# A change to a kernel

A Trainium2 kernel in Tile. Each change is traced through the code before it is run; then its result is given, and at the end why.

## The inputs

From the reference program:

~~~python
D_MODEL = 1024
BATCH = 1
SEQ = 1024
DEPTH = 1
CHUNK = 64
SUB = 16
N_SUB = CHUNK // SUB
EPS = 1e-6
A_HEADS = 8
A_DK = 128
A_KEY = A_HEADS * A_DK
A_DV = D_MODEL // A_HEADS
B_HEADS = 4
B_KEY = D_MODEL // 2
B_DK = B_KEY // B_HEADS
B_DV = D_MODEL // B_HEADS
B_RANK = 16
B_GATE_NORM = 16.0
C_HEADS = 8
C_DK = 128
C_KEY = C_HEADS * C_DK
C_DV = D_MODEL // C_HEADS
C_CONV = 4
C_QKV = 2 * C_KEY + D_MODEL
D_FF = 4 * D_MODEL
N_BRANCH = 3
SPLITS = (A_KEY, A_KEY, D_MODEL, D_MODEL,
          B_KEY, B_KEY, D_MODEL, B_RANK, D_MODEL,
          C_QKV, C_HEADS, C_HEADS, D_MODEL,
          N_BRANCH * D_MODEL)
N_IN = 2 * A_KEY + 2 * D_MODEL + 2 * B_KEY + 2 * D_MODEL + B_RANK + C_QKV + 2 * C_HEADS + D_MODEL + N_BRANCH * D_MODEL
kernel_name = 'hybrid_hgrn2_gla_gdn_encoder'
_first_inputs = setup_inputs
_narrow_inputs = setup_inputs
~~~

The reference program's inputs, by name, type and shape:

~~~text
x: float32 [1, 1024, 1024]
ln_mix_pre: float32 [1, 1024]
ln_mix_post: float32 [1, 1024]
ln_mlp_pre: float32 [1, 1024]
ln_mlp_post: float32 [1, 1024]
w_in: float32 [1, 1024, 14368]
hgrn_lb_logits: float32 [1, 1024]
gla_w_gk: float32 [1, 16, 512]
gla_b_gk: float32 [1, 512]
gdn_conv: float32 [1, 4, 3072]
gdn_a_log: float32 [1, 8]
gdn_dt_bias: float32 [1, 8]
hgrn_onorm: float32 [1, 128]
gla_onorm: float32 [1, 256]
gdn_onorm: float32 [1, 128]
w_out: float32 [1, 1024, 1024]
w_up: float32 [1, 1024, 4096]
w_down: float32 [1, 4096, 1024]
~~~

## The kernel

This version passes the check below. Parts that the changes do not touch are left out, as marked.

~~~python
from contextlib import ExitStack
import numpy as np
import concourse.bass as bass
import concourse.tile as tile
from concourse import mybir
from concourse._compat import with_exitstack
F32 = mybir.dt.float32
F32R = mybir.dt.float32r
I32 = mybir.dt.int32
AF = mybir.ActivationFunctionType
ALU = mybir.AluOpType
AX = mybir.AxisListType
PSUM = bass.MemoryType.PSUM
DRAM = bass.MemoryType.DRAM
P = 128
T = 1024
D = 1024
NK = 8
EPS = 1e-6
DK = 128
SLOT = 516
BIG = 1028
NEG = -1e30
LEVELS = (0, 1, 2, 4, 8, 16)
WTILES, UTILES, UIN, DEPTH, PLAIN = 26, 10, 6, 5, 3
OFF = {}
_o = 0
for _n, _w in (("aq", 1024), ("af", 1024), ("av", 1024), ("ag", 1024), ("bq", 512), ("bk", 512), ("bv", 1024),
# ... lines 29 to 32 left out
def _cols(name, start, n):
    return (OFF[name] + start, n)
# ... lines 35 to 51 left out
def layout(inputs):
    f = {k: np.asarray(v) for k, v in inputs.items()}
    w, up = f["w_in"][0], f["w_up"][0]
    def tiled(m):
        k, n = m.shape
        return np.ascontiguousarray(m.reshape(k // P, P, n).transpose(1, 0, 2))
    def take(segs):
        return tiled(np.concatenate([w[:, s:s + n] for s, n in segs], axis=1))
    def percol(v):
        return np.ascontiguousarray(v.reshape(-1, P).T)
    def rows(v):
        return np.ascontiguousarray(np.broadcast_to(v.reshape(1, -1), (P, v.size)))
    i = np.arange(P)
# ... lines 65 to 81 left out
        "wout": np.stack([tiled(f["w_out"][0][:, c:c + 512]) for c in (0, 512)]),
# ... lines 83 to 96 left out
class Pipe:
    def __init__(self, ctx, tc, a, out):
        self.tc, self.nc, self.a, self.out = tc, tc.nc, a, out
        pool = lambda name, bufs=1, **k: ctx.enter_context(tc.tile_pool(name=name, bufs=bufs, **k))
        self.const = pool("const")
        self.hold = ExitStack()
        self.hp = self.hold.enter_context(tc.tile_pool(name="h", bufs=1, side="right"))
        self.dram = pool("scratch", space=DRAM)
        self.psum = ctx.enter_context(ExitStack())
        self.banks = ExitStack()
        self.pj = self.banks.enter_context(tc.tile_pool(name="pj", bufs=5, space=PSUM))
        self.mx = self.banks.enter_context(tc.tile_pool(name="mx", bufs=3, space=PSUM))
        self.n = 0
        self.ahead = 300
        self.evac = 80
    def name(self, s):
        self.n += 1
        return f"{s}_{self.n}"
    def scratch(self, s, shape):
        return self.dram.tile(list(shape), F32, name=self.name(s))
    def bank(self, s="mx"):
        return self.mx.tile([P, 512], F32, name=self.name(s), tag="mx")
    def pbank(self):
        return self.pj.tile([P, 512], F32, name=self.name("pj"), tag="pj")
    def m(self, s):
        return self.mp.tile([P, SLOT], F32, name=self.name(s), tag="m")
    def c(self, s):
        return self.cp.tile([P, 512], F32, name=self.name(s), tag="c")
    def e(self, s):
        return self.ep.tile([P, 512], F32, name=self.name(s), tag="e")
    def big(self, s, dt=F32, n=1024):
        return self.wp.tile([P, BIG], dt, name=self.name(s), tag="w")[:, :n]
    def w4(self, s, dt=F32):
        return self.big(s, dt)
    def tiny(self, s, n):
        return self.tp.tile([P, 64], F32, name=self.name(s), tag="tiny")[:, :n]
    def split(self, raw, hi, lo):
        return self.nc.scalar.copy(hi, raw), self.nc.vector.tensor_tensor(lo, raw, hi, ALU.subtract)
    def load_w(self, src, nk, width, late=None):
        with self.tc.high_priority(offset=self.ahead):
            return self._load_w(src, nk, width, late)
    def _load_w(self, src, nk, width, late):
        per = 1024 // width
        out = []
        for c in range(0, nk, per):
# ... lines 142 to 145 left out
            hi, lo = (pool.tile([P, BIG], F32R, name=self.name(n), tag="w")[:, :m * width] for n in ("whi", "wlo"))
# ... lines 147 to 149 left out
        return out
    def product(self, bank, stat, mov, close=True, opened=False, more=False):
        n = len(stat)
        def mm(x, y, first, last):
            self.nc.tensor.matmul(bank, x, y, start=first and not (opened or more), stop=last and close, skip_group_check=more)
        for k in range(n):
            (sh, sl), (mh, ml) = stat[k], mov[k]
            mm(sh, mh, k == 0, False)
            mm(sh, ml, False, False)
            mm(sl, mh, False, k == n - 1)
    def rsqrt(self, x, n):
        v = self.nc.vector
        y, t = self.tiny("rs_y", n), self.tiny("rs_t", n)
        v.tensor_scalar(y.bitcast(I32), x.bitcast(I32), 1, None, ALU.logical_shift_right)
        v.tensor_scalar(y.bitcast(I32), y.bitcast(I32), -1.0, float(0x5F3759DF), ALU.mult, ALU.add)
        v.tensor_scalar(x, x, -0.5, None, ALU.mult)
        for i in range(3):
            v.tensor_tensor(t, y, y, ALU.mult)
            v.tensor_tensor(t, t, x, ALU.mult)
            v.scalar_tensor_tensor(x if i == 2 else y, t, 1.5, y, ALU.add, ALU.mult)
    def soon(self):
        return self.tc.high_priority(offset=self.evac)
    def rstd(self, ms, eps):
        v = self.nc.vector
        y, t, h = self.tiny("rq_y", 1), self.tiny("rq_t", 1), self.tiny("rq_h", 1)
        self.nc.scalar.activation(y, ms, AF.Sqrt, bias=eps)
        v.tensor_scalar(h, ms, eps, -0.5, ALU.add, ALU.mult)
        v.reciprocal(y, y)
        v.tensor_tensor(t, y, y, ALU.mult)
        v.tensor_tensor(t, t, h, ALU.mult)
        v.scalar_tensor_tensor(h, t, 1.5, y, ALU.add, ALU.mult)
        return h
def load_consts(p):
    nc, c, a = p.nc, p.const, p.a
    cs = c.tile([P, 5, P], F32, name="cs")
    nc.sync.dma_start(cs, a["consts"])
    p.ident, p.tri, p.neg, p.ones = (cs[:, i, :] for i in range(4))
    p.fold = cs[:, 4, 0:64]
    p.lnpre = c.tile([P, 8], F32, name="lnpre")
    nc.sync.dma_start(p.lnpre, a["lnpre"])
def load_more(p):
    nc, c, a = p.nc, p.const, p.a
    mk = c.tile([P, 6, 64], F32, name="mk")
    nc.sync.dma_start(mk, a["masks"])
    p.masks = mk.bitcast(I32)
    for n, w in (("onorm", 512), ("lbl", 8), ("bgk", 4), ("alog", 8), ("dtb", 8)):
        t = c.tile([P, w], F32, name=n)
        nc.sync.dma_start(t, a[n])
        setattr(p, n, t)
    p.conv = c.tile([P, 24, 4], F32, name="conv")
    nc.sync.dma_start(p.conv, a["conv"])
    nc.vector.tensor_scalar(p.onorm, p.onorm, 0.5, None, ALU.mult)
def lower_bound(p):
    nc, v = p.nc, p.nc.vector
    mx, e, lb, om = (p.const.tile([P, 8], F32, name=n) for n in ("lb_mx", "lb_e", "lb", "lb_om"))
    v.tensor_copy(mx, p.lbl)
    v.tensor_tensor(e, p.lbl, mx, ALU.subtract)
    nc.scalar.activation(e, e, AF.Exp)
    v.reciprocal(mx, e)
    v.tensor_tensor(e, e, mx, ALU.mult)
    v.tensor_tensor(lb, e, e, ALU.subtract)
    v.tensor_scalar(lb, lb, 0.0, 1.0, ALU.max, ALU.min)
    v.tensor_scalar(om, lb, -1.0, 1.0, ALU.mult, ALU.add)
    p.lb, p.om = lb, om
def stage_in(p):
    nc, v = p.nc, p.nc.vector
    hi = p.hp.tile([P, NK, T], F32R, name="hT_hi", tag="hi")
    lo = p.hp.tile([P, NK, T], F32R, name="hT_lo", tag="lo")
    p.h = (hi, lo)
    def front(t):
        xs = []
        for j in range(2):
            xt = p.stage.tile([P, D], F32, name=p.name("x_in"), tag="x_in", bufs=4)
# ... lines 223 to 228 left out
        for xt in xs:
            junk, ms = p.stage.tile([P, D], F32, name=p.name("junk"), tag="junk"), p.tiny("ms_x", 1)
# ... lines 231 to 234 left out
    def back(t, xs):
        dst = slice(t * P, (t + 2) * P)
        for k0 in range(0, NK, 2):
            b = p.bank("xT")
            for i in range(2):
                for j in range(2):
                    o = (2 * i + j) * P
                    nc.tensor.transpose(b[:, o:o + P], xs[j][:, (k0 + i) * P:(k0 + i + 1) * P], p.ident)
            for i in range(2):
                k, s = k0 + i, b[:, 2 * i * P:2 * (i + 1) * P]
                nc.scalar.activation(hi[:, k, dst], s, AF.Identity, scale=p.lnpre[:, k:k + 1])
                v.scalar_tensor_tensor(lo[:, k, dst], s, p.lnpre[:, k:k + 1], hi[:, k, dst], ALU.mult, ALU.subtract)
# ... lines 247 to 249 left out
        ahead = front(t + 2) if t < 6 else None
# ... lines 251 to 253 left out
def h_moving(p, half):
    s = slice(half * 512, half * 512 + 512)
    return [(p.h[0][:, k, s], p.h[1][:, k, s]) for k in range(NK)]
def h_stationary(p, t):
    s = slice(t * P, (t + 1) * P)
    return [(p.h[0][:, k, s], p.h[1][:, k, s]) for k in range(NK)]
def channel(w, j):
    return [(hi[:, j * P:(j + 1) * P], lo[:, j * P:(j + 1) * P]) for hi, lo in w]
def bc(ap, shape):
    return ap.broadcast_to(list(shape))
def small_part(p):
# ... lines 265 to 276 left out
    p.beta = p.const.tile([P, 64], F32, name="beta")
    act.activation(p.beta.rearrange("p (h c) -> p h c", h=8), cab[:, :, 1, :].rearrange("p c h -> p h c"), AF.Sigmoid)
    fb = []
    def decay_exp(heads):
        for hd in heads:
            for half in range(2):
                b = p.bank("fb")
                nc.tensor.matmul(b, wgk[:, hd * P:(hd + 1) * P], sm[half], start=True, stop=True)
                x, t = p.e("fbx"), p.m("fbt")[:, :512]
                act.activation(x, b, AF.Identity, bias=p.bgk[:, hd:hd + 1])
                act.activation(t, x, AF.Abs)
                act.activation(t, t, AF.Exp, scale=-1.0)
                fb.append((hd, half, x, t))
    def decay_log():
        for _, _, x, t in fb:
            act.activation(t, t, AF.Ln, bias=1.0)
            v.scalar_tensor_tensor(x, x, 0.0, t, ALU.min, ALU.subtract)
    def decay_end():
        for hd, half, x, t in fb:
            act.activation(x, x, AF.Exp, scale=1.0 / 16.0)
            p.fbd[hd, half] = p.scratch("fb", [P, 512])
            nc.scalar.dma_start(p.fbd[hd, half], x)
        fb.clear()
# ... lines 300 to 318 left out
    keep = lambda n, s=64: p.const.tile([P, s], F32, name=n)
# ... lines 320 to 360 left out
def projected(p, w):
    def run(half):
        b = p.pbank()
        p.product(b, w, h_moving(p, half))
        return b
    return run
# ... lines 367 to 390 left out
def solve_part(p):
    nc, v = p.nc, p.nc.vector
    keep = lambda n, s=64: p.const.tile([P, s], F32, name=n)
    def turn(x, dst):
        w = p.m("turn")[:, :P]
        v.memset(w, 0.0)
        for a in (0, 64):
            v.tensor_copy(w[a:a + 64, a:a + 64], x[a:a + 64, :])
        b = p.bank("turn")
        nc.tensor.matmul(b[:, 0:64], w, p.fold, start=True, stop=True)
        v.tensor_copy(dst, b[:, 0:64])
    p.early.close()
    yp = p.early.enter_context(p.tc.tile_pool(name="solve", bufs=1, reuse_waits="tile"))
    sv = yp.tile([P, 64, 64], F32, name="sv", tag="y16")
    for i in range(4):
        nc.sync.dma_start(sv[:, 16 * i:16 * i + 16, :], p.dgd[:, 16 * i:16 * i + 16, :])
    diag = sv.rearrange("p j i -> p (j i)")[:, 0:4096:65]
    rows, brows = p.tiny("rows", 64), p.tiny("brows", 64)
    turn(p.beta, brows)
    v.tensor_scalar(rows, diag, EPS, None, ALU.add)
    p.rsqrt(rows, 64)
    v.scalar_tensor_tensor(brows, brows, -1.0, rows, ALU.mult, ALU.mult)
    turn(rows, p.rk)
    p.nrb, p.skbe, p.skd = keep("nrb"), keep("skbe"), keep("skd")
    v.scalar_tensor_tensor(p.nrb, p.rk, -1.0, p.beta, ALU.mult, ALU.mult)
    v.tensor_tensor(p.skbe, p.nrb, p.ebcol, ALU.mult)
    v.tensor_tensor(p.skd, p.rk, p.ekd, ALU.mult)
    yield
    v.tensor_tensor(sv, sv, bc(brows.unsqueeze(1), [P, 64, 64]), ALU.mult)
    yield
    v.tensor_tensor(sv, sv, bc(rows.unsqueeze(2), [P, 64, 64]), ALU.mult)
    v.memset(diag, 1.0)
    yield
    for j in range(1, 63):
        n = 63 - j
        lim = 512 // n
        for c0 in range(0, j, lim):
            m = min(lim, j - c0)
            t3 = yp.tile([P, 512], F32, name=p.name("sv_t"), tag="sv_t", bufs=2)[:, :m * n].rearrange("p (c i) -> p c i", c=m)
            v.tensor_tensor(t3, bc(sv[:, j, j + 1:64].unsqueeze(1), [P, m, n]),
                            bc(sv[:, c0:c0 + m, j:j + 1], [P, m, n]), ALU.mult)
            v.tensor_tensor(sv[:, c0:c0 + m, j + 1:64], sv[:, c0:c0 + m, j + 1:64], t3, ALU.add)
        yield
    p.zsd = p.scratch("zs", [P, 64, 64])
    nc.sync.dma_start(p.zsd, sv)
    p.xsd = p.scratch("xs", [64, 64, 64])
    for i0 in range(0, 64, 8):
        xt = p.m("xt")[0:64, :512].rearrange("p (i j) -> p i j", i=8)
        v.tensor_copy(xt, sv[0:64].rearrange("p j i -> p i j")[:, i0:i0 + 8, :])
        nc.sync.dma_start(p.xsd[:, i0:i0 + 8, :], xt)
    yield
def blocks(t, h):
    return t.rearrange("p (n two h) -> p n two h", two=2, h=h)
def linear_attention(p, q, qx, k, f, v_at, dv, o_out, ss_out):
    nc, v, act, mm = p.nc, p.nc.vector, p.nc.scalar, p.nc.tensor.matmul
    at = p.big("at")
# ... lines 447 to 451 left out
    def put(lev, h, data, c=slice(0, 8)):
        dst = at.rearrange("p (c n two h) -> p c n two h", c=8, two=2, h=h)
        dst = dst[:, c, :, 0 if lev == 0 else 1, :]
        n = 64 // h
        mask = bc(p.masks[:, lev, :].rearrange("p (n h) -> p n h", h=h).unsqueeze(1), [P, c.stop - c.start, n, h])
        v.copy_predicated(dst, mask, data.rearrange("p c (n h) -> p c n h", h=h))
    def update(h):
        fb, qb, kb = blocks(f, h), blocks(q, h), blocks(k, h)
        n = 512 // h
        first, second = fb[:, :, 0, h - 1:h], fb[:, :, 1, h - 1:h]
        v.tensor_tensor(qb[:, :, 1, :], qb[:, :, 1, :], bc(first, [P, n, h]), ALU.mult)
        v.tensor_tensor(kb[:, :, 0, :], kb[:, :, 0, :], bc(second, [P, n, h]), ALU.mult)
        v.tensor_tensor(second, second, first, ALU.mult)
# ... lines 465 to 516 left out
    for c0 in range(0, 8, per):
# ... lines 518 to 521 left out
        for j in range(per):
# ... lines 523 to 526 left out
            if c < 7:
                new = p.sp.tile([P, 256], F32, name=p.name("S"), tag="S")
# ... lines 529 to 535 left out
def evac_o(p, ob, per, dv, c0, o_out, ss_out):
    nc, act = p.nc, p.nc.scalar
    o = p.m("o")[:, :512]
    act.copy(o.rearrange("p (c i) -> p c i", c=per), ob)
    o3 = o.rearrange("p (c i) -> p c i", c=per)
    for j in range(per):
        junk = p.gp.tile([P, 256], F32, name=p.name("junk"), tag="gt")
        act.activation(junk[:, :dv], o3[:, j, :], AF.Square, accum_out=ss_out[:, c0 + j:c0 + j + 1])
        o_out.append(o3[:, j, :])
# ... lines 545 to 560 left out
def even(t):
    return t.rearrange("p (i two) -> p i two", two=2)[:, :, 0]
def odd(t):
    return t.rearrange("p (c i two) -> p c i two", c=4, two=2)[:, :, :, 1]
def first64(t):
    return t.rearrange("p (c s i) -> p c s i", c=4, s=2)[:, :, 0, :]
# ... lines 567 to 596 left out
def token_pairs(p, w):
    for t in range(0, 8, 2):
        b = p.pbank().rearrange("p (t n) -> p t n", t=2)
        for j in range(2):
            p.product(b[:, j, :], h_stationary(p, t + j), w)
        yield t, b
def first_project(p, w, ready):
    tiles = []
    p.narrow = p.m("narrow")[:, :256].rearrange("p (t n) -> p t n", t=8)
# ... lines 606 to 617 left out
def v_project(p, w):
    tiles = []
    for t, b in token_pairs(p, w):
        if t % 4 == 0:
            vt = p.w4("v").rearrange("p (t n) -> p t n", t=4)
        with p.soon():
            p.nc.scalar.copy(vt[:, t % 4:t % 4 + 2, :], b)
        tiles += [vt[:, t % 4, :], vt[:, t % 4 + 1, :]]
    return tiles
def c_project(p, w, h):
    q, vv = (conv_silu(p, projected(p, channel(w, i)), i * 16 + h, n) for i, n in enumerate(("cq", "cv")))
    return [(q[:, s], vv[:, s]) for s in (slice(0, 512), slice(512, 1024))]
def delta_rule(p, st, q, vv, h, half, o_out, ss_out, sq_out):
# ... lines 631 to 664 left out
    at = p.m("atc")[:, :512]
# ... lines 666 to 680 left out
    for c in range(4):
        s = slice(c * P, (c + 1) * P)
        begun = not (half == 0 and c == 0)
        last = half == 1 and c == 3
# ... lines 685 to 689 left out
        mm(b[:, 0:P], z3[:, c, :], vb[:, s], start=True, stop=True)
        act.copy(vn[:, s], b[:, 0:P])
        if not last:
            b = p.bank("dS")
            mm(b[:, 0:P], kd[:, s], vn[:, s], start=True, stop=True)
        mm(ob[:, c, :], at[:, s], vn[:, s], start=not begun, stop=True)
        if not last:
            new = p.sp.tile([P, 256], F32, name=p.name("S"), tag="S")
            if begun:
                v.scalar_tensor_tensor(new[:, :P], st[0][:, :P], p.alast[:, r0 + c:r0 + c + 1], b[:, 0:P],
                                       ALU.mult, ALU.add)
            else:
                v.tensor_copy(new[:, :P], b[:, 0:P])
            st[0] = new
    evac_o(p, ob, 4, P, 0, o_out, ss_out)
def gates(p, w, onorm, o, rstd, y, first, store):
    nc, v, act = p.nc, p.nc.vector, p.nc.scalar
    for t, b in token_pairs(p, w):
        sg = p.gp.tile([P, 2, 256], F32, name=p.name("gs"), tag="gs")
        with p.soon():
            act.activation(sg[:, :, 0:128], b[:, :, 0:128], AF.Silu)
            act.activation(sg[:, :, 128:256], b[:, :, 128:256], AF.Tanh, scale=0.5)
        gt = p.gp.tile([P, 2, 128], F32, name=p.name("gt"), tag="gt")
# ... lines 713 to 715 left out
        for j in range(2):
            dst = y2[:, j, :] if first else gt[:, j, :]
            v.scalar_tensor_tensor(dst, o[t + j], rstd[:, t + j:t + j + 1], gt[:, j, :], ALU.mult, ALU.mult)
        if not first:
            v.tensor_tensor(y2, y2, gt, ALU.add)
        if store is not None:
            nc.sync.dma_start(store[t * P:(t + 2) * P, :].rearrange("(t p) n -> p t n", p=P), y2)
ORDER = """
first small lb d0 a00 A00 VB0 k0 k1 k2 k3 a01 d1 inv1 d2 A01 inv12 b0 B0 Ga00 d3 inv18 Ga01 Gb00 solved
Gb01 c00 a10 c01 C00 C01 VA1 A10 Gc00 c11 Gc01 a11 A11 b1 VB1 B1 c10 Gb10 Ga10 Ga11 C10 C11 a20 VA2 A20
a21 Gb11 Gc10 A21 b2 VB2 B2 c20 Gb20 Ga20 C20 c21 Gc11 C21 a30 VA3 Ga21 Gb21 A30 a31 Gc20 A31 b3 VB3 B3
c30 Gb30 Gc21 Ga31 c31 Ga30 C30 C31 Gb31 Gc30 Gc31
""".split()
def mixers(p):
    nc, v = p.nc, p.nc.vector
    a = p.a
    p.rk = p.const.tile([P, 64], F32, name="rk")
    p.dgd = p.scratch("dg", [P, 64, 64])
    p.yab = [[p.scratch("yab", [T, P]) for _ in range(2)] for _ in range(4)]
    p.ksd, p.ntd, p.yd, p.fad, p.kad, p.ylast = {}, {}, {}, {}, {}, {}
    for g in range(3):
        p.yd[g] = [p.scratch("y", [T, P]) for _ in range(2)]
    w256 = lambda key: (a["w256"][I256[key]], NK, 256)
    w128 = lambda key: (a["w128"][I128[key]], NK, 128)
    solver = solve_part(p)
    def advance(n):
        def run():
            for _ in range(n):
                next(solver, None)
        return [(None, run)]
    def solved():
        for _ in solver:
            pass
        p.early.close()
        p.late = ExitStack()
        p.cp = p.late.enter_context(p.tc.tile_pool(name="cp", bufs=10, reuse_waits="tile"))
    G = [{} for _ in range(4)]
    def start(g):
        for n, w in (("ra", 16), ("rb", 8), ("rc", 16), ("sq", 16)):
            G[g][n] = p.rp.tile([P, w], F32, name=p.name(n), tag=n)
        G[g]["oa"], G[g]["ob"], G[g]["oc"] = [[], []], [[]], [[], []]
    def values(n, g):
        def run(w):
            G[g][n] = v_project(p, w)
        return [(w256((n, g)), run)]
    def a_in(g, j):
        def run(w):
            G[g]["A", j] = a_project(p, w, 2 * g + j)
        return [(w128(("A", 2 * g + j)), run)]
    def b_in(g):
        def run(w):
            G[g]["B"] = b_project(p, w, g)
        return [(w256(("B", g)), run)]
    def c_in(g, j):
        def run(w):
            G[g]["C", j] = c_project(p, w, 2 * g + j)
        return [(w256(("C", 2 * g + j)), run)]
    def mix_a(g, j):
        def run():
            if "oa" not in G[g]:
                start(g)
            linear_attention(p, *G[g].pop(("A", j)), lambda t: G[g]["VA"][t][:, j * 128:(j + 1) * 128], 128,
                             G[g]["oa"][j], G[g]["ra"][:, j * 8:j * 8 + 8])
        return [(None, run)]
    def mix_b(g):
        def run():
            linear_attention(p, *G[g].pop("B"), lambda t: G[g]["VB"][t], 256, G[g]["ob"][0], G[g]["rb"][:, 0:8])
        return [(None, run)]
    def mix_c(g, j):
        def run():
            st = [None]
            for half in range(2):
                q, vv = G[g]["C", j][half]
                s = slice(j * 8 + half * 4, j * 8 + half * 4 + 4)
                delta_rule(p, st, q, vv, 2 * g + j, half, G[g]["oc"][j], G[g]["rc"][:, s], G[g]["sq"][:, s])
        return [(None, run)]
    def gate(branch, g, j):
        def run(w):
            H = G[g]
# ... lines 795 to 829 left out
    def keys(pair):
        return [(w256(("ck", pair)), lambda w: keys_part(p, w, pair))]
    def decays(pair):
        return [(w256(("af", pair)), lambda w: decay_part(p, w, pair))]
    small = small_part(p)
    more = [(None, lambda: next(small))]
    def first():
        with p.tc.tile_pool(name="stage", bufs=1) as p.stage:
            stage = stage_in(p)
            next(stage)
            load(order[0])
            load(order[1])
            G[0]["VA"] = first_project(p, loaded.pop(order[0]), lambda: next(stage))
        p.early = ExitStack()
        p.ep = p.early.enter_context(p.tc.tile_pool(name="early", bufs=8, reuse_waits="tile"))
        load_more(p)
    parts = {"a": a_in, "A": mix_a, "b": b_in, "B": mix_b, "c": c_in, "C": mix_c,
             "VA": lambda g: values("VA", g), "VB": lambda g: values("VB", g), "d": decays,
             "k": lambda i: more + keys(i), "Ga": lambda g, j: gate("a", g, j), "Gb": lambda g, j: gate("b", g, j),
             "Gc": lambda g, j: gate("c", g, j), "inv": lambda *n: advance(int("".join(map(str, n)))),
             "first": lambda: [((a["wfirst"], NK, 288), None), (None, first)], "small": lambda: more,
             "lb": lambda: [(None, lambda: lower_bound(p))], "solved": lambda: [(None, solved)]}
    steps = []
    for word in ORDER:
        name = word.rstrip("0123456789")
        steps += parts[name](*map(int, word[len(name):]))
    order = [i for i, s in enumerate(steps) if s[0] is not None]
    loaded = {}
    def load(i):
        if i not in loaded:
            loaded[i] = p.load_w(*steps[i][0])
    for i, (w, fn) in enumerate(steps):
        if fn is None:
            continue
        if w is None:
            fn()
        else:
            for j in [j for j in order if j > i][:1]:
                load(j)
            fn(loaded.pop(i))
def out_proj(p):
    nc, v, act = p.nc, p.nc.vector, p.nc.scalar
    hi = p.hp.tile([P, NK, T], F32R, name="h2_hi", tag="hi")
    lo = p.hp.tile([P, NK, T], F32R, name="h2_lo", tag="lo")
    w = [p.load_w(p.a["wout"][0], NK, 512), p.load_w(p.a["wout"][1], NK, 512, late=p.wq)]
    ups = up_first(p)
    rows = []
    for n in range(2):
        r = [p.m("lnrow")[:, :512] for _ in range(2)]
        for c in range(2):
            nc.sync.dma_start(r[c], p.a["lnrow"][n, :, c * 512:(c + 1) * 512])
        rows.append(r)
    p.x1d = [p.scratch("x1", [P, D]) for _ in range(8)]
    def lift(t):
        yT = []
        yt = [p.m("y_in")[:, :512] for _ in range(2)]
        src = [yt[k // 4][:, k % 4 * P:(k % 4 + 1) * P] for k in range(6)]
        for k in range(6):
            nc.sync.dma_start(src[k], p.yd[k // 2][k % 2][t * P:(t + 1) * P, :])
        src += [p.ylast[j][t // 4][:, t % 4, :] for j in range(2)]
        for c in range(2):
            b = p.bank("yT")
            for k in range(4):
                nc.tensor.transpose(b[:, k * P:(k + 1) * P], src[4 * c + k], p.ident)
            yh = p.mp.tile([P, SLOT], F32R, name=p.name("yh"), tag="m")[:, :512]
            yl = p.mp.tile([P, SLOT], F32R, name=p.name("yl"), tag="m")[:, :512]
            p.split(b, yh, yl)
            yT += [(yh[:, k * P:(k + 1) * P], yl[:, k * P:(k + 1) * P]) for k in range(4)]
        return yT
    def mult(yT):
        banks = []
        for c in range(2):
            b = p.pbank()
            p.product(b, yT, w[c])
            banks.append(b)
        return banks
    def residual(t, banks):
        e, ms = p.tiny("e_o", 1), p.tiny("ms_o", 2)
        xs = []
        for c in range(2):
            x, z = p.first.tile([P, 512], F32, name=p.name("x_res"), tag="first"), p.m("mixed")[:, :512]
            nc.sync.dma_start(x, p.a["x"][t * P:(t + 1) * P, c * 512:(c + 1) * 512])
            act.activation(z, banks[c], AF.Square, scale=D ** -0.5, accum_out=ms[:, c:c + 1])
            xs.append((x, z))
        v.tensor_scalar(e, ms[:, 0:1], EPS, None, ALU.add)
        r = p.rstd(ms[:, 1:2], e)
        e, ms = p.tiny("e_2", 1), p.tiny("ms_2", 2)
        for c, (x, z) in enumerate(xs):
            v.scalar_tensor_tensor(z, banks[c], r, rows[0][c], ALU.mult, ALU.mult)
            v.tensor_tensor(x, z, x, ALU.add)
            nc.sync.dma_start(p.x1d[t][:, c * 512:(c + 1) * 512], x)
            act.activation(z, x, AF.Square, scale=D ** -0.5, accum_out=ms[:, c:c + 1])
        v.tensor_scalar(e, ms[:, 0:1], EPS, None, ALU.add)
        r = p.rstd(ms[:, 1:2], e)
        for c, (x, z) in enumerate(xs):
            v.scalar_tensor_tensor(z, x, r, rows[1][c], ALU.mult, ALU.mult)
        return [z for _, z in xs]
    def turn(t, h2):
        for c in range(2):
            b = p.bank("h2T")
            for k in range(4):
                nc.tensor.transpose(b[:, k * P:(k + 1) * P], h2[c][:, k * P:(k + 1) * P], p.ident)
            b3 = b.rearrange("p (k i) -> p k i", k=4)
            d = (slice(None), slice(4 * c, 4 * c + 4), slice(t * P, (t + 1) * P))
            p.split(b3, hi[d], lo[d])
    yT = [lift(0), lift(1)]
    banks = mult(yT.pop(0))
    h2 = None
    for t in range(8):
        done = residual(t, banks)
        if t < 6:
            yT.append(lift(t + 2))
        if t < 7:
            banks = mult(yT.pop(0))
        if t:
            turn(t - 1, h2)
        h2 = done
    turn(7, h2)
    p.h = (hi, lo)
    ups()
def up_first(p):
    act = p.nc.scalar
    w = []
    with p.tc.high_priority(offset=p.ahead):
        for q in range(0, 4, 2):
            raw = p.w4("wraw")
            p.nc.sync.dma_start(raw.rearrange("p (k n) -> p k n", n=512), p.a["wup"][0][:, q:q + 2, :])
            for i in range(2):
                if q + i == 0:
                    hi, lo = (p.mp.tile([P, SLOT], F32R, name=p.name(n), tag="m")[:, :512] for n in ("whi", "wlo"))
                else:
                    both = (p.wq if q == 0 else p.wp).tile([P, BIG], F32R, name=p.name("wboth"), tag="w")
                    hi, lo = both[:, :512], both[:, 512:1024]
                p.split(raw[:, i * 512:(i + 1) * 512], hi, lo)
                w.append((hi, lo))
    def run():
        p.u0 = {}
        for j in range(2):
            for i in range(2):
                b = p.pbank()
                stat = [(hi[:, k * P:(k + 1) * P], lo[:, k * P:(k + 1) * P]) for hi, lo in w[2 * i:2 * i + 2] for k in range(4)]
                p.product(b, stat, h_moving(p, j))
                t = p.first.tile([P, 512], F32, name=p.name("u0"), tag="first")
                act.activation(t, b, AF.Relu)
                act.activation(t, t, AF.Square)
                p.u0[i, j] = t
    return run
def mlp(p):
    nc, v, act = p.nc, p.nc.vector, p.nc.scalar
    ps_pool = p.psum.enter_context(p.tc.tile_pool(name="ps", bufs=8, space=PSUM, reuse_waits="tile"))
    left = ExitStack()
    wp = left.enter_context(p.tc.tile_pool(name="mw", bufs=WTILES, reuse_waits="tile"))
    upper = ExitStack()
    up = upper.enter_context(p.tc.tile_pool(name="mu", bufs=UTILES, reuse_waits="tile"))
    comb = ExitStack()
    cp = comb.enter_context(p.tc.tile_pool(name="comb", bufs=1, side="right", reuse_waits="tile"))
    def bank():
        return ps_pool.tile([P, 512], F32, name=p.name("ps"), tag="ps")
    def wt(s, dt=F32):
        return wp.tile([P, 512], dt, name=p.name(s), tag="mw")
    def ut(s):
        return up.tile([P, 512], F32, name=p.name(s), tag="mu")
    def halves(raw):
        hi, lo = wt("whi", F32R), wt("wlo", F32R)
        p.split(raw, hi, lo)
        return hi, lo
    def add(dst, x, y):
        v.tensor_tensor(dst, x, y, ALU.add)
    def sub(dst, x, y):
        v.tensor_tensor(dst, x, y, ALU.subtract)
    hi, lo = p.h
    def block(kh, j):
        r = (slice(None), slice(4 * kh, 4 * kh + 4), slice(512 * j, 512 * j + 512))
        return hi[r], lo[r]
    B = {"11": block(0, 0), "12": block(0, 1), "21": block(1, 0), "22": block(1, 1)}
    T = {}
    for n in ("T1", "T2", "T3"):
        T[n] = tuple(cp.tile([P, 4, 512], F32R, name=n + x) for x in ("hi", "lo"))
    T["T4"] = B["12"]
    def combine(k):
        r = {}
        for n in ("11", "12", "21", "22"):
            r[n] = ut("r" + n)
            add(r[n], B[n][0][:, k, :], B[n][1][:, k, :])
        sub(r["11"], r["12"], r["11"])
        sub(r["12"], r["22"], r["12"])
        sub(r["22"], r["22"], r["11"])
        sub(r["21"], r["21"], r["22"])
        for n, x in (("T1", "11"), ("T3", "12"), ("T2", "22")):
            p.split(r[x], T[n][0][:, k, :], T[n][1][:, k, :])
        return r["21"]
    def mov(x):
        return [(x[0][:, k, :], x[1][:, k, :]) for k in range(4)]
    def stat(w):
        return [(w[0][:, k * P:(k + 1) * P], w[1][:, k * P:(k + 1) * P]) for k in range(4)]
    ud = {}
    def keep(n, m, t):
        ud[n, m] = p.scratch("ud", [P, 512])
        nc.gpsimd.dma_start(ud[n, m], t)
    def squared(t):
        act.activation(t, t, AF.Relu)
        act.activation(t, t, AF.Square)
    def spread(m, c):
        a11, a21, a12, a22 = c
        s1, s2, s3, s4 = (ut(f"us{i}") if m < PLAIN else first(f"us{i}") for i in range(1, 5))
        keep("A11", m, a11)
        keep("A12", m, a12)
        keep("A22", m, a22)
        add(s1, a21, a22)
        sub(s2, s1, a11)
        sub(s3, a11, a21)
        sub(s4, a12, s2)
        for i, t in enumerate((s1, s2, s3, s4)):
            keep(f"S{i + 1}", m, t)
    def first(s):
        return p.first.tile([P, 512], F32, name=p.name(s), tag="first")
    def load_up(m):
        with p.tc.high_priority(offset=p.ahead):
            raw = [wt("uraw") for _ in range(4)]
            for q in range(4):
                nc.sync.dma_start(raw[q], p.a["wup"][m, :, q, :])
        return raw
# ... lines 1052 to 1069 left out
    def up_fast(m, raw):
        a11, a12, a21, a22 = raw
        with p.tc.high_priority(offset=p.ahead // 2):
# ... lines 1073 to 1079 left out
            hs4 = halves(s4)
            sub(s3, a11, a21)
            hs3 = halves(s3)
            h12 = halves(a12)
            h22 = halves(a22)
        X, Z, Y = bank(), bank(), bank()
        q1, q5, u2, u3 = (ut(n) for n in ("q1", "q5", "u2", "u3"))
        p.product(X, stat(h11), mov(B["11"]))
        act.copy(q1, X)
        p.product(Z, stat(hs1), mov(T["T1"]))
        act.copy(q5, Z)
        p.product(X, stat(hs2), mov(T["T2"]), more=True)
        act.copy(u2, X)
        p.product(Z, stat(hs4), mov(B["22"]), more=True)
        add(u2, Z, u2)
        p.product(X, stat(hs3), mov(T["T3"]), more=True)
        act.copy(u3, X)
        p.product(Y, stat(h12), mov(B["21"]))
        add(q1, Y, q1)
        p.product(X, stat(h22), mov(T["T4"]), more=True)
        add(q5, u3, q5)
        act.activation(u3, X, AF.Relu)
        act.activation(u3, u3, AF.Square)
        for t in (q1, u2, q5):
            squared(t)
        spread(m, (q1, u2, u3, q5))
    raws = [load_up(m) for m in range(1, PLAIN)]
    ahead = load_up(PLAIN)
    up_plain(raws)
    for m in range(PLAIN, 16):
        raw, ahead = ahead, load_up(m + 1) if m < 15 else None
        up_fast(m, raw)
    comb.close()
# ... lines 1113 to 1115 left out
    dp = right.enter_context(p.tc.tile_pool(name="dw", bufs=1, side="right", reuse_waits="tile"))
    def cached(n, kk):
        return dp.tile([P, 512], F32, name=p.name(n), tag=f"{n}{kk}")
    def acc(s):
        return [dp.tile([P, 512], F32, name=f"{s}_{tt}") for tt in range(4)]
    c22, c12 = ([cached(n, kk) for kk in range(16)] for n in "cb")
    q1, q5 = (acc(n) for n in ("q1", "q5"))
    uin = [dp.tile([P, 512], F32, name=p.name("uin"), tag=f"uin{i}") for i in range(UIN)]
    c11 = [cached("a", kk) for kk in range(16)]
    u2 = acc("u2")
    row = dp.tile([P, 1024], F32, name="row3")
    b21, turns = {}, [0]
    def load_u(n, kk):
        i = turns[0]
        turns[0] += 1
        t = uin[i] if i < UIN else dp.tile([P, 512], F32, name=p.name("uin"), tag=f"uin{i % UIN}")
        return t, nc.sync.dma_start(t, ud[n, kk])
    def operand(n, kk, get):
        if n == "B11":
            get(c11[kk], kk, 0, 0)
            return c11[kk]
        if n == "T1":
            get(c12[kk], kk, 0, 1)
            sub(c12[kk], c12[kk], c11[kk])
            return c12[kk]
        if n == "T2":
            get(c22[kk], kk, 1, 1)
            sub(c12[kk], c22[kk], c12[kk])
            return c12[kk]
        if n == "B22":
            return c22[kk]
        if n == "T3":
            t = wt("t3")
            sub(t, c12[kk], c11[kk])
            return t
        if n == "B21":
            b21[kk] = cached("a", kk)
            get(b21[kk], kk, 1, 0)
            return b21[kk]
        t = wt("t4")
        sub(t, b21[kk], c12[kk])
        return t
    def step(an, bn, kk):
        with p.tc.high_priority(offset=p.ahead):
            u, ins = load_u(an, kk)
        def get(t, kk, kh, nh):
            with p.tc.high_priority(offset=p.ahead), p.tc.issue_after(ins.ins):
                nc.sync.dma_start(t, p.a["wdown"][kk, :, kh, nh, :])
        with p.tc.high_priority(offset=p.ahead // 2):
            out = []
            for raw in (u, operand(bn, kk, get)):
                hi, lo = wt("whi", F32R), wt("wlo", F32R)
                marks = p.split(raw, hi, lo)
                out.append((hi, lo))
        return out, marks
    def tiles(u, tt):
        return [(u[0][:, tt * P:(tt + 1) * P], u[1][:, tt * P:(tt + 1) * P])]
    def series(banks, an, bn, more, last=0, after=None):
        held = []
        for kk in range(16):
            (u, w), marks = step(an, bn, kk)
            if after is not None and 0 <= kk - DEPTH < 4:
                with p.tc.issue_after(marks[0].ins), p.tc.issue_after(marks[1].ins):
                    after(kk - DEPTH)
            if kk >= 16 - last:
                held.append((u, w))
                continue
            for tt in range(4):
                p.product(banks[tt], tiles(u, tt), [w], opened=kk > 0, more=more, close=kk == 15)
        for tt in range(4 if last else 0):
            for i, (u, w) in enumerate(held):
                p.product(banks[tt], tiles(u, tt), [w], opened=True, more=more, close=i == last - 1)
    def partial(t, z, ms, c):
        act.activation(spare(t, 2), z, AF.Square, scale=D ** -0.5, accum_out=ms[:, c:c + 1])
    def spare(t, i):
        return cached("c", t % 4 * 4 + i)
    def finish(t, zs, x1, ms, first):
        v.tensor_scalar(ms[:, 2:3], ms[:, first:first + 1], EPS, None, ALU.add)
        r = p.rstd(ms[:, 1 - first:2 - first], ms[:, 2:3])
        for c in (first, 1 - first):
            s = slice(c * 512, (c + 1) * 512)
            o = spare(t, 3) if t > 3 and c != first else zs[c]
            v.scalar_tensor_tensor(o, zs[c], r, row[:, s], ALU.mult, ALU.mult)
            v.tensor_tensor(o, o, x1[c], ALU.add)
            nc.sync.dma_start(p.out[t * P:(t + 1) * P, s], o)
    def residual(t):
        x1 = [spare(t, c) for c in range(2)]
        for c in range(2):
            nc.gpsimd.dma_start(x1[c], p.x1d[t][:, c * 512:(c + 1) * 512])
        return x1
    X, Z = [bank() for _ in range(4)], [bank() for _ in range(4)]
    series(X, "A11", "B11", False)
    series(Z, "S1", "T1", False, 0, lambda tt: act.copy(q1[tt], X[tt]))
    nc.sync.dma_start(row, p.a["lnrow"][2])
    series(X, "S2", "T2", True, 0, lambda tt: act.copy(q5[tt], Z[tt]))
    series(Z, "S4", "B22", True, 0, lambda tt: act.copy(u2[tt], X[tt]))
    series(X, "S3", "T3", True, 0, lambda tt: add(u2[tt], Z[tt], u2[tt]))
    Y = [bank() for _ in range(4)]
    series(Y, "A12", "B21", False, 0, lambda tt: add(q5[tt], X[tt], q5[tt]))
    low = []
    def high(tt):
        ms, hs = p.tiny("ms_f", 3), p.tiny("ms_g", 3)
        add(q1[tt], Y[tt], q1[tt])
        partial(tt, u2[tt], ms, 1)
        partial(tt, q1[tt], ms, 0)
        finish(tt, [q1[tt], u2[tt]], residual(tt), ms, 1)
        partial(4 + tt, q5[tt], hs, 1)
        low.append((hs, residual(4 + tt)))
    series(X, "A22", "T4", True, 4, high)
    for tt in range(4):
        hs, x1 = low[tt]
        partial(4 + tt, X[tt], hs, 0)
        finish(4 + tt, [X[tt], q5[tt]], x1, hs, 1)
    right.close()
    left.close()
@with_exitstack
def hybrid_encoder_kernel(ctx: ExitStack, tc: tile.TileContext, a: dict, out: bass.AP):
    p = Pipe(ctx, tc, a, out)
    p.tp = ctx.enter_context(tc.tile_pool(name="tiny", bufs=12))
    p.eps = p.const.tile([P, 1], F32, name="eps")
    p.nc.vector.memset(p.eps, EPS)
    p.nc.scalar.activation(p.tiny("warm", 1), p.eps, AF.Sqrt)
    with ExitStack() as mid:
        p.wp = mid.enter_context(tc.tile_pool(name="w", bufs=16))
        p.mp = mid.enter_context(tc.tile_pool(name="m", bufs=17))
        with ExitStack() as mix:
            p.sp, p.gp, p.rp = (mix.enter_context(tc.tile_pool(name=n, bufs=b)) for n, b in (("sp", 4), ("gp", 2), ("rp", 2)))
            mixers(p)
            p.late.close()
        p.first = p.hold.enter_context(tc.tile_pool(name="first", bufs=4, side="right", reuse_waits="tile"))
        p.wq = mid.enter_context(tc.tile_pool(name="wq", bufs=5, reuse_waits="tile"))
        out_proj(p)
    p.banks.close()
    mlp(p)
_INS = ['x', 'ln_mix_pre', 'ln_mix_post', 'ln_mlp_pre', 'ln_mlp_post', 'w_in', 'hgrn_lb_logits', 'gla_w_gk',
        'gla_b_gk', 'gdn_conv', 'gdn_a_log', 'gdn_dt_bias', 'hgrn_onorm', 'gla_onorm', 'gdn_onorm', 'w_out',
        'w_up', 'w_down']
def kernel(**inputs):
    import concourse.bacc as _bacc
    from concourse.bass_utils import run_bass_kernel_spmd as _run
    nc = _bacc.Bacc("TRN2", target_bir_lowering=False, num_devices=1)
    arrays, args = {}, {}
    for name, v in layout({n: inputs[n] for n in _INS}).items():
        v = np.ascontiguousarray(v)
        arrays[f"in_{name}_dram"] = v
        args[name] = nc.dram_tensor(f"in_{name}_dram", v.shape, mybir.dt.from_np(v.dtype), kind="ExternalInput").ap()
    out = nc.dram_tensor("out_0_dram", (T, D), F32, kind="ExternalOutput").ap()
    with tile.TileContext(nc) as tc:
        hybrid_encoder_kernel(tc, args, out)
    r = _run(nc, [arrays], core_ids=[0])
    return r.results[0]["out_0_dram"].reshape(1, T, D)
~~~

## The check

Each version is built for the chip and then run in the instruction-level simulator with its race detector on. The run must end, and the outputs must be finite and agree with the reference within bounds. A version can fail by a data race, a semaphore race, a deadlock, NaN or inf, wrong values, a read of memory that it has not written, or a refusal by the build. The simulator fills memory that was never written with NaN and refuses most reads of bytes that still belong to an earlier tile. Tile gives a tile its slot at its first write; tiles of one tag take their slots in the order in which the code first writes them, while other ready work may be reordered; a deadlock over slots is found when the kernel is built.

## Change 1, to the kernel above

~~~diff
--- before.py
+++ after.py
@@ -22,7 +22,7 @@
 BIG = 1028
 NEG = -1e30
 LEVELS = (0, 1, 2, 4, 8, 16)
-WTILES, UTILES, UIN, DEPTH, PLAIN = 26, 10, 6, 5, 3
+WTILES, UTILES, UIN, DEPTH, PLAIN, EARLY = 26, 10, 4, 5, 3, 3
 OFF = {}
 _o = 0
 for _n, _w in (("aq", 1024), ("af", 1024), ("av", 1024), ("ag", 1024), ("bq", 512), ("bk", 512), ("bv", 1024),
@@ -733,8 +733,9 @@
     p.dgd = p.scratch("dg", [P, 64, 64])
     p.yab = [[p.scratch("yab", [T, P]) for _ in range(2)] for _ in range(4)]
     p.ksd, p.ntd, p.yd, p.fad, p.kad, p.ylast = {}, {}, {}, {}, {}, {}
+    p.yall = p.scratch("y", [T, 768])
     for g in range(3):
-        p.yd[g] = [p.scratch("y", [T, P]) for _ in range(2)]
+        p.yd[g] = [p.yall[:, (2 * g + j) * P:(2 * g + j + 1) * P] for j in range(2)]
     w256 = lambda key: (a["w256"][I256[key]], NK, 256)
     w128 = lambda key: (a["w128"][I128[key]], NK, 128)
     solver = solve_part(p)
@@ -871,21 +872,14 @@
     nc, v, act = p.nc, p.nc.vector, p.nc.scalar
     hi = p.hp.tile([P, NK, T], F32R, name="h2_hi", tag="hi")
     lo = p.hp.tile([P, NK, T], F32R, name="h2_lo", tag="lo")
-    w = [p.load_w(p.a["wout"][0], NK, 512), p.load_w(p.a["wout"][1], NK, 512, late=p.wq)]
-    ups = up_first(p)
-    rows = []
-    for n in range(2):
-        r = [p.m("lnrow")[:, :512] for _ in range(2)]
-        for c in range(2):
-            nc.sync.dma_start(r[c], p.a["lnrow"][n, :, c * 512:(c + 1) * 512])
-        rows.append(r)
     p.x1d = [p.scratch("x1", [P, D]) for _ in range(8)]
     def lift(t):
         yT = []
         yt = [p.m("y_in")[:, :512] for _ in range(2)]
         src = [yt[k // 4][:, k % 4 * P:(k % 4 + 1) * P] for k in range(6)]
-        for k in range(6):
-            nc.sync.dma_start(src[k], p.yd[k // 2][k % 2][t * P:(t + 1) * P, :])
+        with p.tc.high_priority(offset=p.ahead + 50 if t < 2 else 0):
+            for i, n in ((0, 512), (1, 256)):
+                nc.sync.dma_start(yt[i][:, :n], p.yall[t * P:(t + 1) * P, i * 512:i * 512 + n])
         src += [p.ylast[j][t // 4][:, t % 4, :] for j in range(2)]
         for c in range(2):
             b = p.bank("yT")
@@ -933,14 +927,23 @@
             d = (slice(None), slice(4 * c, 4 * c + 4), slice(t * P, (t + 1) * P))
             p.split(b3, hi[d], lo[d])
     yT = [lift(0), lift(1)]
+    w = [p.load_w(p.a["wout"][0], NK, 512), p.load_w(p.a["wout"][1], NK, 512, late=p.wq)]
+    rows = []
+    for n in range(2):
+        r = [p.m("lnrow")[:, :512] for _ in range(2)]
+        for c in range(2):
+            nc.sync.dma_start(r[c], p.a["lnrow"][n, :, c * 512:(c + 1) * 512])
+        rows.append(r)
     banks = mult(yT.pop(0))
-    h2 = None
+    h2 = ups = None
     for t in range(8):
         done = residual(t, banks)
         if t < 6:
             yT.append(lift(t + 2))
         if t < 7:
             banks = mult(yT.pop(0))
+        if t == 1:
+            ups = up_first(p)
         if t:
             turn(t - 1, h2)
         h2 = done
@@ -950,7 +953,7 @@
 def up_first(p):
     act = p.nc.scalar
     w = []
-    with p.tc.high_priority(offset=p.ahead):
+    with p.tc.high_priority(offset=0):
         for q in range(0, 4, 2):
             raw = p.w4("wraw")
             p.nc.sync.dma_start(raw.rearrange("p (k n) -> p k n", n=512), p.a["wup"][0][:, q:q + 2, :])
@@ -1122,19 +1125,34 @@
     q1, q5 = (acc(n) for n in ("q1", "q5"))
     uin = [dp.tile([P, 512], F32, name=p.name("uin"), tag=f"uin{i}") for i in range(UIN)]
     c11 = [cached("a", kk) for kk in range(16)]
+    b21 = [dp.tile([P, 512], F32, name=p.name("b21"), tag=f"b21{i}") for i in range(UIN)]
     u2 = acc("u2")
     row = dp.tile([P, 1024], F32, name="row3")
-    b21, turns = {}, [0]
+    turns = [0, 0]
     def load_u(n, kk):
         i = turns[0]
         turns[0] += 1
         t = uin[i] if i < UIN else dp.tile([P, 512], F32, name=p.name("uin"), tag=f"uin{i % UIN}")
         return t, nc.sync.dma_start(t, ud[n, kk])
     def operand(n, kk, get):
+        if n == "B11" and kk < EARLY:
+            t = wt("win")
+            get(t, kk, 0, 0)
+            return t
         if n == "B11":
             get(c11[kk], kk, 0, 0)
             return c11[kk]
+        if n == "B21" or n == "T4":
+            i = turns[1]
+            turns[1] += 1
+            t = b21[i] if i < UIN else dp.tile([P, 512], F32, name=p.name("b21"), tag=f"b21{i % UIN}")
+            get(t, kk, 1, 0)
+            if n == "T4":
+                sub(t, t, c12[kk])
+            return t
         if n == "T1":
+            if kk < EARLY:
+                get(c11[kk], kk, 0, 0)
             get(c12[kk], kk, 0, 1)
             sub(c12[kk], c12[kk], c11[kk])
             return c12[kk]
@@ -1144,16 +1162,8 @@
             return c12[kk]
         if n == "B22":
             return c22[kk]
-        if n == "T3":
-            t = wt("t3")
-            sub(t, c12[kk], c11[kk])
-            return t
-        if n == "B21":
-            b21[kk] = cached("a", kk)
-            get(b21[kk], kk, 1, 0)
-            return b21[kk]
-        t = wt("t4")
-        sub(t, b21[kk], c12[kk])
+        t = wt("t3")
+        sub(t, c12[kk], c11[kk])
         return t
     def step(an, bn, kk):
         with p.tc.high_priority(offset=p.ahead):
@@ -1204,24 +1214,27 @@
             nc.gpsimd.dma_start(x1[c], p.x1d[t][:, c * 512:(c + 1) * 512])
         return x1
     X, Z = [bank() for _ in range(4)], [bank() for _ in range(4)]
+    low = []
+    def high(tt):
+        ms = p.tiny("ms_f", 3)
+        add(u2[tt], Z[tt], u2[tt])
+        partial(tt, q1[tt], ms, 0)
+        partial(tt, u2[tt], ms, 1)
+        finish(tt, [q1[tt], u2[tt]], residual(tt), ms, 0)
+    def wait(tt):
+        hs = p.tiny("ms_g", 3)
+        add(q5[tt], X[tt], q5[tt])
+        partial(4 + tt, q5[tt], hs, 1)
+        low.append((hs, residual(4 + tt)))
     series(X, "A11", "B11", False)
-    series(Z, "S1", "T1", False, 0, lambda tt: act.copy(q1[tt], X[tt]))
+    series(Z, "A12", "B21", False, 0, lambda tt: act.copy(q1[tt], X[tt]))
     nc.sync.dma_start(row, p.a["lnrow"][2])
+    Y, Z = Z, [bank() for _ in range(4)]
+    series(Z, "S1", "T1", False, 0, lambda tt: add(q1[tt], Y[tt], q1[tt]))
     series(X, "S2", "T2", True, 0, lambda tt: act.copy(q5[tt], Z[tt]))
     series(Z, "S4", "B22", True, 0, lambda tt: act.copy(u2[tt], X[tt]))
-    series(X, "S3", "T3", True, 0, lambda tt: add(u2[tt], Z[tt], u2[tt]))
-    Y = [bank() for _ in range(4)]
-    series(Y, "A12", "B21", False, 0, lambda tt: add(q5[tt], X[tt], q5[tt]))
-    low = []
-    def high(tt):
-        ms, hs = p.tiny("ms_f", 3), p.tiny("ms_g", 3)
-        add(q1[tt], Y[tt], q1[tt])
-        partial(tt, u2[tt], ms, 1)
-        partial(tt, q1[tt], ms, 0)
-        finish(tt, [q1[tt], u2[tt]], residual(tt), ms, 1)
-        partial(4 + tt, q5[tt], hs, 1)
-        low.append((hs, residual(4 + tt)))
-    series(X, "A22", "T4", True, 4, high)
+    series(X, "S3", "T3", True, 0, high)
+    series(X, "A22", "T4", True, 4, wait)
     for tt in range(4):
         hs, x1 = low[tt]
         partial(4 + tt, X[tt], hs, 0)
~~~

### Trace

1. The hunks, in order.
   - Constants: `UIN` 6→4, new `EARLY` 3.
   - `mixers`: six `p.yd` scratches become column slices of one `p.yall` [1024, 768].
   - `out_proj`: `lift(0), lift(1)` move ahead of the weight and `lnrow` loads. `lift` reads `p.yall` with two DMAs of 512 and 256 columns. `up_first` moves to t == 1 (tags m, w).
   - `up_first`: priority offset becomes 0.
   - Down half: new tags `b210..b213`. `B11` for kk < 3 uses a `wt("win")` tile, and `c11[kk]` is then loaded in T1. B21 and T4 load through the `b21` ring.
   - Series order: A11, A12 into the first Z (renamed Y), then S1 into four new `bank()` tiles, S2, S4, S3, A22. Hooks are redistributed (tag ps, 8 slots).

2. `p.yall` names. Group g, head j stored columns (2g+j)·128, and `p.yd[k // 2][k % 2]` used to be read for k = 0..5, which is column k·128. The new DMAs put columns 0..511 in `yt[0]` and 512..767 in `yt[1][:, :256]`. `src[k]` is `yt[k // 4]` at (k % 4)·128, so k=0 is 0, k=3 is 384, and k=5 is `yt[1]` 128..255. These agree. The writer is `store[t * P:(t + 2) * P, :]`, and a slice with 128 columns still fits its rearrange. Every column of 768 has a g, j writer (2·2+1 = 5, ending at 768). `gate`, which passes the store, is partly left out.

3. `out_proj` slots in tag m (17). Can the later `up_first` starve? At t=1 the printed holders are rows 4, yT(2) 4, z(0) 2 and z(1) 2, making 12. `lift(3)` writes two `yt`, and both are released after their transposes; its four yh/yl bring the count to 16. `mult` of yT(2) then frees 4 before the two `up_first` halves are needed, and its operands were written earlier. Earlier the two halves were held from the start, so pressure falls. Whether `p.ylast` also sits in this tag is in unprinted lines of `gate`. `ups` is set at t == 1 and called after t == 7, so it is not None.

4. Down-half operands. A11: kk = 0, 1, 2 load `wt("win")`; `c11[0..2]` are first loaded in T1 by `if kk < EARLY: get(c11[kk], kk, 0, 0)`, before `sub(c12[kk], c12[kk], c11[kk])`; kk = 3 uses `c11[3]`, loaded in A11. T3 reads `c11` only after T1. T4 is B21 − c12 with c12 holding T2, and `get(t, kk, 1, 0)` writes before `sub(t, t, c12[kk])`. The ring: `turns[1]` runs 0..31 over B21 then T4, with the first four using the preset tiles and later ones a new tile on the same tag. All writes are in SBUF on VectorE or by DMA, which is legal. No missing writer appears.

5. Space. `uin` loses 2 tiles and `b21` gains 4, so the net is +2·2 KiB = 4 KiB per partition. The constant pool is partly left out, so the total cannot be formed.

6. Algebra of the new order. q1 = A11·B11 (copied from X) + A12·B21 (`add(q1[tt], Y[tt], q1[tt])`). X then continues with S2, S3 and A22 under `more=True`, and Z with S4. u2 takes the S2 sum from X during S4, then Z in `high`. q5 takes Z after S1, then X in `wait`. These are the same sums as before. `finish(..., 0)` uses `ms[:, 0:1]` plus EPS and `ms[:, 1:2]`, both filled by `partial`. Values agree.

7. Spares in `high` now come during S3: `cached("c", t % 4 * 4 + i)`. The old c22 tiles were last read in the B22 series, while T3 reads only c12 and c11. The spare therefore waits only on earlier accesses.

8. PSUM slots. `ps_pool` has bufs=8. X takes 4, the first Z takes 4. `Y, Z = Z, [bank() for _ in range(4)]` makes four more tiles, whose first write is S1's kk = 0 product, tt = 0..3. Who holds the eight slots then? X is still live: S2 writes the same tiles. So the new Z[tt] can only get a slot from a Y tile, and each Y tile is released after its last reader.

9. That last reader is the hook of the same series: `series(Z, "S1", "T1", False, 0, lambda tt: add(q1[tt], Y[tt], q1[tt]))`. With DEPTH = 5, `after(kk - DEPTH)` runs at kk = 5, 6, 7, 8 for tt = 0, 1, 2, 3. It sits inside `p.tc.issue_after(marks[1].ins)`, so the VectorE `add` is ordered behind the VectorE split of that kk's second operand. Question: can the splits up to kk = 8 be done while the kk = 0 products still lack banks?

10. Count of tag `mw`, WTILES = 26. Each S1 step takes four: hi, lo for u and hi, lo for w. T1 itself adds none.
    - kk = 0..5 take tiles 1..24, so the kk = 5 split can run once the A12 tiles are freed; `add` of tt = 0 runs, Y[0] is released and Z[0] is written.
    - kk = 6: the u split takes tiles 25 and 26, and the w split needs 27 and 28. All 26 slots are held by S1 steps 0..6.
    - A slot returns only when step 0's tiles are read for the last time. `for tt in range(4): p.product(banks[tt], tiles(u, tt), [w], ...)` reads u's hi and lo and w's hi and lo for each tt, so none is released before tt = 3 of kk = 0.

11. The cycle. The kk = 0, tt = 1 product needs Z[1]'s slot, which needs `add` of Y[1]. That is placed after the kk = 6 marks, whose w `lo` is tile 28. Tile 28 needs a step-0 tile released, and that needs tt = 1..3 of kk = 0 done. Even without tile 28, Z[3] would wait for the kk = 8 marks, which need 36 tiles.

12. Could something else free it? A PSUM slot from X: no, since S2 uses the same X later in the code. A wt slot from A12: those are released when its matmuls end and are already in the 26. Does reordering help? The hook's edge fixes `add` behind the split, and tiles of one tag are first written in code order, so kk = 6's w tiles cannot be skipped. The Y matmuls themselves are complete, so only this edge blocks.

13. Does the former order have the same shape? There each hook reads banks that the running series does not newly take: Y was created after Z's reads in the S3 series had released Z's slots. `series(Z, "A12", "B21", ...)` in the new order is also safe, since its hook reads X while it writes the already free first Z. A11 has no hook, so its three extra `win` tiles only delay steps. S2, S4, S3 and A22 accumulate into banks already owned. The fault is confined to S1.

14. Weighing. Data flow, names and values hold in the printed lines, and the space total stays open. The slot cycle at S1, kk = 0, tt = 1 against kk = 6 holds on every schedule, and slot allocation is settled during the build. The forecast is that the build reports a deadlock over slots between tags `ps` and `mw`.

Verdict before the run: it deadlocks (chance of passing: 4 in 100).

### Result

The version deadlocked.

~~~text
DeadlockException: Deadlock detected!
Tile uin_3503_21511 (needed by I-21512, InstDMACopy from kernel.py::1136) is waiting for a slot of tag 'uin3' of pool 'dw' (bufs=1); all of that tag's slots are held by uin_3483_21413.
Tile uin_3508_21535 (needed by I-21536, InstDMACopy from kernel.py::1136) is waiting for a slot of tag 'uin0' of pool 'dw' (bufs=1); all of that tag's slots are held by uin_3488_21438.
Tile uin_3513_21559 (needed by I-21560, InstDMACopy from kernel.py::1136) is waiting for a slot of tag 'uin1' of pool 'dw' (bufs=1); all of that tag's slots are held by uin_3493_21463.
Tile whi_3481_21396 (needed by I-21398, InstTensorCopy from kernel.py::134) is waiting for a slot of tag 'mw' of pool 'mw' (bufs=26); all of that tag's slots are held by whi_3449_21245, whi_3451_21249, whi_3454_21270, whi_3456_21274, whi_3459_21295, whi_3461_21299, whi_3464_21319, whi_3466_21323, whi_3469_21343, whi_3471_21347, whi_3474_21367, whi_3476_21371, whi_3479_21392, wlo_3450_21246, wlo_3452_21250, wlo_3455_21271, wlo_3457_21275, wlo_3460_21296, wlo_3462_21300, wlo_3465_21320, wlo_3467_21324, wlo_3470_21344, wlo_3472_21348, wlo_3475_21368, wlo_3477_21372, wlo_3480_21393.
Tile ps_3445_21237 (needed by I-21256, InstMatmult from kernel.py::154) is waiting for a slot of tag 'ps' of pool 'ps' (bufs=8); all of that tag's slots are held by ps_3265_20476, ps_3266_20477, ps_3267_20478, ps_3268_20479, ps_3270_20481, ps_3271_20482, ps_3272_20483, ps_3444_21236.
Tile uin_3518_21583 (needed by I-21584, InstDMACopy from kernel.py::1136) is waiting for a slot of tag 'uin2' of pool 'dw' (bufs=1); all of that tag's slots are held by uin_3498_21487.
If the tiles on a line above must be live at the same time, raise bufs= for their tag or give some of them another tag.
  line 1276, in kernel: with tile.TileContext(nc) as tc:
~~~

## Trying a fix

Steps 8 to 11 found it: `ps_3445` is Z[1], Y[1] to Y[3] hold slots, `whi_3481` lacks an `mw` slot. The `q1` adds must precede S1. Likewise `wait` reads X after A22 products; its `q5` add must precede A22, or values are wrong.

~~~diff
--- before.py
+++ after.py
@@ -1224,5 +1224,4 @@
     def wait(tt):
         hs = p.tiny("ms_g", 3)
-        add(q5[tt], X[tt], q5[tt])
         partial(4 + tt, q5[tt], hs, 1)
         low.append((hs, residual(4 + tt)))
@@ -1231,8 +1230,12 @@
     nc.sync.dma_start(row, p.a["lnrow"][2])
     Y, Z = Z, [bank() for _ in range(4)]
-    series(Z, "S1", "T1", False, 0, lambda tt: add(q1[tt], Y[tt], q1[tt]))
+    for tt in range(4):
+        add(q1[tt], Y[tt], q1[tt])
+    series(Z, "S1", "T1", False)
     series(X, "S2", "T2", True, 0, lambda tt: act.copy(q5[tt], Z[tt]))
     series(Z, "S4", "B22", True, 0, lambda tt: act.copy(u2[tt], X[tt]))
     series(X, "S3", "T3", True, 0, high)
+    for tt in range(4):
+        add(q5[tt], X[tt], q5[tt])
     series(X, "A22", "T4", True, 4, wait)
     for tt in range(4):
~~~

The four `q1` adds now need only finished Y products and the earlier copies, so all Y banks free without any S1 split and the cycle is gone. The `q5` adds now read X exactly after S3, and Tile holds A22's writes behind them. No tile or byte is added. The remaining risk is a hidden fault in the new `b21` ring, the shared `p.yall` or the spares during S3; none shows in the printed lines. Chance of passing: 87 in 100.

The patched version passed the check.

The run confirms that both patched places together pass; neither was tested alone, and the patched version was not run on a chip. The patch cures the deadlock and keeps the new series order. It gives up the delayed placing of the `q1` and `q5` adds. "The `q1` adds must precede S1" is too strong: hooks at kk 0 to 3 would need at most 16 `mw` tiles. The printed lines show no third place.

## Why change 1 failed

The rule comes from the check's text and the pool's 8 slots: a PSUM tile gets its slot at its first write, so its old holder's last reader must not wait for that write. The S3 hook had emptied Z before Y was first written. For `q5`, program order decides: a hook in the series that accumulates into X reads partial sums of that series. Its add formerly ran during A12, before A22.

On a chip. The build stops while the instructions are being ordered, so no program exists and nothing reaches a chip.

The trace in hindsight. The forecast of a deadlock was right, and steps 8 to 11 decided it. Step 6 is false where it says that the sums are the same as before, and so is step 14 where it says that the values hold. The last sentence of step 13, that the fault is confined to S1, holds for the slot cycle only. `wait` first runs at kk 5 of A22, after the products of kk 0 to 4 in code order, so its add would have taken in part of A22·T4. The values would have been wrong without the deadlock. The first run stopped before any value was computed; the patched version has that add ahead of A22 and passed. The pass also shows that step 5's space fits, though the total itself stays uncounted. Steps 2 and 3 left `gate`'s store and the tag of `p.ylast` open; the patch touches neither, and the pass shows no fault there.

To carry over. When a series of matmuls takes new PSUM tiles while its own delayed hook is what frees the old ones, count the operand slots needed to reach each hook against those that only the blocked matmuls can free. When a hook reads the banks that its own series accumulates into, check which products come before it.
